# A change to a kernel

A Trainium2 kernel in Tile. Each change is traced through the code before it is run; then its result is given, and at the end why.

## The inputs

From the reference program:

~~~python
D_MODEL = 1024
BATCH = 1
SEQ = 512
DEPTH = 2
GLA_HEADS = 4
GLA_DK = D_MODEL // 2 // GLA_HEADS
GLA_DV = D_MODEL // GLA_HEADS
GLA_GATE_RANK = 16
GLA_TAU = 16.0
GLA_CHUNK = 64
NSA_HEADS = 16
NSA_GROUPS = 4
NSA_HPG = NSA_HEADS // NSA_GROUPS
NSA_HEAD_DIM = D_MODEL // NSA_HEADS
CMP_BLOCK = 32
CMP_STRIDE = 16
CMP_HIDDEN = 256
SLC_BLOCK = 64
SLC_TOP_N = 16
WINDOW = 512
Q_BLOCK = 128
ROPE_THETA = 500000.0
ROT_DIM = NSA_HEAD_DIM // 4
N_EXPERTS = 16
N_EXPERT_GROUPS = 4
EXPERTS_PER_GROUP = N_EXPERTS // N_EXPERT_GROUPS
TOP_K = 2
D_FF_EXPERT = D_MODEL // 4
DN_ALPHA = (2 * DEPTH) ** 0.25
DN_BETA = (8 * DEPTH) ** -0.25
LN_EPS = 1e-5
NEG = -1e30
BIG = 1e30
N_GLA_LAYERS = (DEPTH + 1) // 2
N_NSA_LAYERS = DEPTH // 2
GLA_IN = 2 * GLA_HEADS * GLA_DK + 2 * GLA_HEADS * GLA_DV + GLA_GATE_RANK
NSA_IN = NSA_HEADS * NSA_HEAD_DIM + 6 * NSA_GROUPS * NSA_HEAD_DIM + 3 * NSA_HEADS
kernel_name = 'hybrid_gla_nsa_moe_deepnorm'
_drawn_inputs = setup_inputs
def setup_inputs(seed: int = 0) -> dict:
    key = jax.random.key(seed)
    ks = jax.random.split(key, 20)
    f32 = jnp.float32
    def nrm(k, shape, scale):
        return jax.random.normal(k, shape, f32) * scale
    D = D_MODEL
    nG, nN = N_GLA_LAYERS, N_NSA_LAYERS
    cmp_in = CMP_BLOCK * NSA_HEAD_DIM
    return {
        'x': nrm(ks[0], (BATCH, SEQ, D), 1.0),
        'gla_w_in': nrm(ks[1], (nG, D, GLA_IN), D ** -0.5),
        'gla_w_gate_up': nrm(ks[2], (nG, GLA_GATE_RANK, GLA_HEADS * GLA_DK), GLA_GATE_RANK ** -0.5),
        'gla_b_gate': nrm(ks[3], (nG, GLA_HEADS * GLA_DK), 0.1),
        'gla_norm_g': 1.0 + nrm(ks[4], (nG, GLA_DV), 0.02),
        'gla_w_out': nrm(ks[5], (nG, GLA_HEADS * GLA_DV, D), DN_BETA * (GLA_HEADS * GLA_DV) ** -0.5),
        'nsa_w_in': nrm(ks[6], (nN, D, NSA_IN), D ** -0.5),
        'nsa_w_cmp_k1': nrm(ks[7], (nN, cmp_in, CMP_HIDDEN), cmp_in ** -0.5),
        'nsa_w_cmp_k2': nrm(ks[8], (nN, CMP_HIDDEN, NSA_HEAD_DIM), CMP_HIDDEN ** -0.5),
        'nsa_w_cmp_v1': nrm(ks[9], (nN, cmp_in, CMP_HIDDEN), cmp_in ** -0.5),
        'nsa_w_cmp_v2': nrm(ks[10], (nN, CMP_HIDDEN, NSA_HEAD_DIM), CMP_HIDDEN ** -0.5),
        'nsa_cmp_pe': nrm(ks[11], (nN, CMP_BLOCK, NSA_HEAD_DIM), 0.1),
        'nsa_w_out': nrm(ks[12], (nN, NSA_HEADS * NSA_HEAD_DIM, D), DN_BETA * (NSA_HEADS * NSA_HEAD_DIM) ** -0.5),
        'moe_w_router': nrm(ks[13], (D, N_EXPERTS), D ** -0.5),
        'moe_b_router': nrm(ks[14], (N_EXPERTS,), 0.01),
        'moe_w_gate': nrm(ks[15], (DEPTH, N_EXPERTS, D, D_FF_EXPERT), D ** -0.5),
        'moe_w_up': nrm(ks[16], (DEPTH, N_EXPERTS, D, D_FF_EXPERT), D ** -0.5),
        'moe_w_down': nrm(ks[17], (DEPTH, N_EXPERTS, D_FF_EXPERT, D), DN_BETA * D_FF_EXPERT ** -0.5),
        'ln_g': 1.0 + nrm(ks[18], (DEPTH, 2, D), 0.02),
        'ln_b': nrm(ks[19], (DEPTH, 2, D), 0.02),
    }
def setup_inputs(seed=0):
    import zlib
    import numpy as np
    out = dict(_drawn_inputs(seed))
    spreads = {}
    factors = {'gla_norm_g': 4.232, 'nsa_cmp_pe': 5.331}
    for name, (base, spread) in spreads.items():
        noise = np.random.default_rng([zlib.crc32(name.encode()), seed]).standard_normal(out[name].shape)
        drawn = base * np.exp(spread * noise) if base else spread * noise
        out[name] = __import__('jax').numpy.asarray(drawn.astype(out[name].dtype))
    for name, factor in factors.items():
        out[name] = (out[name] * factor).astype(out[name].dtype)
    return out
~~~

## The kernel

This version passes the check below. Parts that the changes do not touch are left out, as marked.

~~~python
import math
from contextlib import ExitStack, contextmanager
import concourse.bass as bass
import concourse.tile as tile
from concourse import mybir
from concourse._compat import with_exitstack
from concourse.masks import make_identity
F32 = mybir.dt.float32
F16 = mybir.dt.float16
BF16 = mybir.dt.bfloat16
I32 = mybir.dt.int32
U8 = mybir.dt.uint8
AF = mybir.ActivationFunctionType
OP = mybir.AluOpType
AX = mybir.AxisListType
P = 128
D = 1024
KT = 8
NT = 4
S = 512
WS = 64.0
IWS = 1.0 / WS
ALPHA = 4 ** 0.25
EPS = 1e-5
NE = 16
CAP = 96
SLOTS = NE * CAP
GTOP = 16.0
PUMPS = (5, 5, 5, 5, 5, 5, 5, 5, 5, 5, 5, 5, 5, 8, 5, 4, 5, 5, 5, 5)
HI_BY = 'daeeee'
LO_BY = 'pdp'
OUT_POOL = (0, 1), (1, 1), (2, 1)
PRELUDE = ("r0 r1 o0 t2 r2 oa s2 ob rt rs c0 r3 t3 s3 c1 xb",
           "r0 r1 xa o0 t2 oa s2 r2 rt ob rs c0 r3 t3 s3 c1 xb")
ATTN_FILL = {3: (9, 11, 11, 14), 2: (17, 18, 19, 23), 1: (25, 28, 33), 0: (32,)}
AHEAD = 2
HOT_BY = "ddp"
UNIT_BY = "dddppppppp"
NSA_FIRST = (4, 6, 8, 0)
OTT = 1
REST_AT = (0, 2, 3, 4)
CMP_AT = 4
# ... lines 43 to 49 stand in the diff
NSU = 4
NHL = dict(l=4, a=3)
RINGS = "aaallll" * 3 + "aaalllll" * 3 + "aaa", "aaallll" * 7
KEEP = 3
HS = 16.0
HINT = mybir.BranchHintType.__args__[0]
NEG = -1e30
class Trunk:
    def __init__(self, ctx, tc, a, out):
        self.ctx, self.tc, self.nc, self.a, self.out = ctx, tc, tc.nc, a, out
        pool = lambda name, bufs, **kw: ctx.enter_context(tc.tile_pool(name=name, bufs=bufs, **kw))
        self.cst = pool("cst", 1)
        self.wp = pool("wp", 1)
        self.xp = pool("xp", 1)
        self.ps = pool("ps", 8, space=bass.MemoryType.PSUM)
        self.dr = pool("dr", 1, space=bass.MemoryType.DRAM)
        self.ph, self.big, self.na2 = None, None, 0
        self.hl, self.ring, self.unit = dict(l=self.wp), False, 0
        self.queue, self.lazy = [], []
        self.consts()
    @contextmanager
    def phase(self, name, na2=0, **kw):
        old = self.ph, self.big, self.na2
        with self.tc.tile_pool(name=name, bufs=1, reuse_waits="tile", **kw) as p:
            self.ph = p
            if na2:
                self.big, self.na2 = p, na2
            yield
        self.ph, self.big, self.na2 = old
    def table_of(self, func, after=None):
        with self.behind(after):
            self.nc.scalar.activation(self.tmp([P, 1], F32, "warm", 1), self.identf[:, 0:1], func)
    def later(self, *fns):
        self.queue.extend(fns)
    def pump(self, n=None):
        for _ in range(len(self.queue)):
            self.queue.pop(0)()
        n = len(self.lazy) if n is None else min(n, len(self.lazy))
        for _ in range(n):
            self.lazy.pop(0)()
    def drain(self):
        while self.queue or self.lazy:
            self.pump()
    def const(self, shape, dt, name):
        return self.cst.tile(shape, dt, name=name, tag=name)
    def bank(self, dt=F32):
        return self.ps.tile([P, 512] if dt == F32 else [P, 1024], dt, name="bank", tag="bank")
    def xtile(self, name):
        return self.xp.tile([P, D], F32, name=name, tag="x", bufs=5)
    def A2(self, name="A2"):
        return self.big.tile([P, D], F32, name=name, tag="A2", bufs=self.na2)
    def row(self, name):
        return self.xp.tile([P, D], F32, name=name, tag="T", bufs=5)
    def xt_tile(self, name="xt"):
        return self.xp.tile([P, 2, KT, P], F16, name=name, tag="T", bufs=5)
    def tmp(self, shape, dt, tag, bufs=2):
        return self.ph.tile(shape, dt, name=tag, tag=tag, bufs=bufs)
    def consts(self):
        nc, a = self.nc, self.a
        self.identf = self.const([P, P], F32, "identf")
        make_identity(nc, self.identf)
        self.ident = self.const([P, P], F16, "ident")
        nc.vector.tensor_copy(self.ident, self.identf)
        self.small = {}
    def load_small(self, group, pool):
        src = self.a["small_" + group]
        sm = pool.tile(list(src.shape), F32, name="small_" + group, tag="small_" + group)
        self.nc.sync.dma_start(sm, src)
        o = 0
        for name, n in SMALL[group]:
            self.small[name] = sm[:, o:o + n]
            o += n
    def bcast(self, name, row, n, pool=None, tag=None):
        t = (pool or self.cst).tile([P, n], F32, name=tag or name, tag=tag or name)
        self.nc.sync.dma_start(t, bass.AP(tensor=row.tensor, offset=row.offset, ap=[[0, P], [1, n]]))
        return t
    def ln_params(self, i):
        r = []
        for n in ("lng", "lnb"):
            row = self.a[n][i:i + 1]
            t = self.xp.tile([P, D], F32, name=n, tag="ln", bufs=2)
            self.nc.sync.dma_start(t, bass.AP(tensor=row.tensor, offset=row.offset, ap=[[0, P], [1, D]]))
            r.append(t)
        return r
    def fetch(self, src, slot=None, eng=None, spare=False, cuts=1, each=None):
# ... lines 135 to 138 left out
            st = self.wb.tile([P, 2048], F32, name="wsu", tag="wsu", bufs=NSU)
        else:
            st = self.wp.tile([P, 2048], F32, name="wst", tag="wst", bufs=NST)
# ... lines 142 to 147 left out
    def split(self, unit, after=(), eng=None, each=None):
        nc = self.nc
        st, slot = unit
        hl = self.hl[slot].tile([P, 2, 2048], F16, name="wh" + slot, tag="wh" + slot, bufs=NHL[slot])
        with self.behind(*after):
            for c in range(WCH):
                if each:
                    each(c)
                s = slice(c * 2048 // WCH, (c + 1) * 2048 // WCH)
                self.hi_ins = nc.scalar.activation(hl[:, 0, s], st[:, s], AF.Copy, scale=WS)
                if eng is None:
                    nc.vector.scalar_tensor_tensor(hl[:, 1, s], st[:, s], WS, hl[:, 0, s], op0=OP.mult, op1=OP.subtract)
                else:
                    eng.tensor_scalar(st[:, s], st[:, s], WS, 1.0, op0=OP.mult, op1=OP.mult)
                    eng.tensor_sub(hl[:, 1, s], st[:, s], hl[:, 0, s])
        return hl[:, 0], hl[:, 1]
    def fetch_aside(self, src, slot="l"):
        t = self.hl["a"].tile([P, 2, 2048], F16, name="wha", tag="wha", bufs=NHL["a"])
        st = t.rearrange("p i n -> p (i n)").bitcast(F32)
        self.nc.sync.dma_start(st, src)
        return st, slot
    def load_unit(self, src, after=(), slot=None, eng=None, spare=False, cuts=1, by=None):
        return self.split(self.fetch(src, slot, eng, spare, cuts), after, by)
    def fetch_to(self, n):
        for u in range(self.fetched, min(n, 3 * NE)):
            src = self.a["moe"][self.layer, u // 3, u % 3]
            self.st[u] = self.fetch(src, spare=(u - self.base) % (NST + NSU) >= NST)
            self.fetched += 1
    def take(self, n, after=(), eng=None):
        for u in range(self.taken, min(self.taken + n, 3 * NE)):
            self.W[u // 3].append(self.split(self.st.pop(u), after, eng))
# ... lines 179 to 202 left out
    def hilo(self, hi, lo, src):
        self.hi_ins = self.nc.scalar.activation(hi, src, AF.Copy)
# ... lines 205 to 228 left out
    def load_x_rows(self):
        self.x = []
        for t in range(NT):
            self.x.append(self.xtile(f"x{t}"))
# ... lines 233 to 280 left out
    def finish_out(self, store):
# ... lines 282 to 291 left out
        after = None
        for pair in ((0, 1), (2, 3)):
# ... lines 294 to 308 left out
            after = V.scalar_tensor_tensor(b, mean, -1.0, z, op0=OP.mult, op1=OP.mult)
# ... lines 310 to 322 left out
    def sum_last(self, t, full=False):
        self.bns[t] = self.tmp([P, 2, 6], F32, "bn", 4)
        out = []
        for n in range(2):
# ... lines 327 to 334 left out
            out.append(ps)
# ... lines 336 to 370 left out
    def turn(self, t):
        self.xT[t] = self.transpose_split(self.x[t], f"xt{t}")
        self.turned = self.hi_ins
# ... lines 374 to 382 left out
    def gla(self):
# ... lines 384 to 396 left out
        def x_in(c):
            xs.append(self.xtile("xs"))
# ... lines 399 to 406 left out
        wq = [self.split(unit, each=x_split), None]
# ... lines 408 to 421 left out
        wq[1] = self.split(unit2)
        gl = self.tmp([P, S], F32, "glow", 1)
        with self.behind(self.hi_ins):
# ... lines 425 to 442 left out
        for h in range(4):
# ... lines 444 to 446 left out
            E.append((a2[:, :S], a2[:, S:]))
            Z.append(z)
        def gates():
# ... lines 450 to 460 left out
            for h in range(4):
# ... lines 462 to 468 left out
                dec.append(d)
# ... lines 470 to 507 left out
        for h in range(4):
# ... lines 509 to 511 left out
            if h == 2:
                self.queue.pop(0)()
# ... lines 514 to 540 left out
        def heads(p):
# ... lines 542 to 546 left out
            for h in range(4):
# ... lines 548 to 567 left out
                pos.append(po)
# ... lines 569 to 577 left out
        for u in range(8):
            if u + 2 < 8:
                wv.append(self.load_unit(W[6 + u]))
# ... lines 581 to 616 left out
        self.before = self.const([P, P], F16, "before")
        nc.vector.tensor_scalar(self.before, jp, 0.0, None, op0=OP.is_gt)
# ... lines 619 to 741 left out
    def moe(self, layer, xT, ahead=()):
# ... lines 743 to 757 left out
        def collect(e, ts):
            oh, banks = part[e]
            for half in range(2):
                if ts[0] == self.order[0]:
                    banks.append(self.bank())
# ... lines 763 to 808 left out
        for name in PRELUDE[layer].split():
# ... lines 810 to 820 left out
        def up(e):
            wg, wu, _ = self.W[e]
            xh, oh = XH.pop(e)
# ... lines 824 to 846 left out
        def down(e):
            wd = self.W[e][2]
            hh, gs = part_e.pop(e)
            if e >= NE - KEEP:
                yh = self.row("yh").bitcast(F16).rearrange("p (i d) -> p i d", i=2)
                self.yh.append(yh)
# ... lines 853 to 892 left out
    def dense_moe(self, layer, xT, gm, ci):
        nc, tc, a = self.nc, self.tc, self.a
        load = nc.values_load(ci[0:1, 0:1], min_val=0, max_val=2 * S)
        with tc.If(load > CAP, label=f"dense{layer}"):
            dm = self.tmp([P, NT, NE], F32, "rt_dm", 1)
            nc.vector.tensor_scalar(dm, gm, IWS / HS, None, op0=OP.mult)
            with tc.For_i(0, NE, 1) as e:
                buf = self.row("dw")
                st, hl = buf[:, :512], buf[:, 512:].bitcast(F16).rearrange("p (i n) -> p i n", i=2)
                def load_piece(i, c):
                    src = a["moe"][layer, bass.ds(e, 1), i].rearrange("o p f -> (o p) f")
# ... lines 904 to 913 left out
                for i in range(2):
# ... lines 915 to 925 left out
                    gu.append(b)
# ... lines 927 to 993 left out
    def nsa_proj(self, first, PT):
# ... lines 995 to 1047 left out
        waiting, self.kc = [], False
# ... lines 1049 to 1163 left out
        def maxima(g):
# ... lines 1165 to 1200 left out
            for t in range(NT):
                for b in range(2):
                    for h1 in range(0, 4, (4, 4, 2, 2)[t]):
                        self.lazy.append(lambda t=t, b=b, h1=h1: part(t, b, h1))
# ... lines 1205 to 1207 left out
            else:
                waiting.append(rest)
# ... lines 1210 to 1254 left out
        by = lambda i: nc.gpsimd if UNIT_BY[i] == "p" else None
        ws = [self.load_unit(srcs[i], eng=nc.gpsimd, by=by(i)) for i in range(2)]
        gates()
        for i, r in enumerate(run):
            ws.append(self.load_unit(srcs[i + 2], eng=None if i else nc.gpsimd, by=by(i + 2)))
# ... lines 1260 to 1265 left out
        ws.append(self.load_unit(srcs[9], by=by(9)))
# ... lines 1267 to 1273 left out
    def nsa_attn(self, T, pool, early, rest, kcA, kcB, vc, kA, kB, V, VF, qA, qB, gate):
# ... lines 1275 to 1278 left out
        def split(hi, lo, src, ps=None, share=False):
            i = cnt[0]
            cnt[0] += 1
            how = HI_BY[i % len(HI_BY)]
            if how == "e" and ps is not None:
                self.exp_ins = nc.scalar.activation(hi, ps, AF.Exp)
            elif how in "ea":
                nc.scalar.activation(hi, src, AF.Copy)
            else:
                nc.vector.tensor_copy(hi, src)
            if share and ps is not None and LO_BY[i % len(LO_BY)] == "p":
                nc.gpsimd.tensor_sub(lo, src, hi)
            else:
                nc.vector.tensor_sub(lo, src, hi)
        def cmp_scores(t):
# ... lines 1294 to 1306 left out
            split(pch[:, 0], pch[:, 1], pc)
            return pch
        def scores(t, g, b):
            ph = self.wp.tile([P, 4, 2, S], F16, name="ph", tag="wst", bufs=NST)
            for j in range(t, -1, -1):
# ... lines 1312 to 1322 left out
                if not exact:
                    split(ph[:, j, 0], ph[:, j, 1], pf, None if j == t else st, t == NT - 1)
            return ph
        def pv(t, g, b, ph):
            ob = self.bank()
            for h in range(4):
                hs = slice(h * P, (h + 1) * P)
                o0 = ob[:, h * 65:(h + 1) * 65]
                exact = t < NT - 1
                if exact:
                    pf = ph[:, t].rearrange("p i q -> p (i q)").bitcast(F32)
                    nc.tensor.matmul(o0, pf[:, hs], VF[b][t][:, g], start=True, stop=(t == 0))
                last = t if exact else t + 1
                for j in range(last):
                    nc.tensor.matmul(o0, ph[:, j, 0, hs], V[b][j][:, g, 0:65], start=(j == 0 and not exact), stop=False)
                    nc.tensor.matmul(o0[:, :64], ph[:, j, 0, hs], V[b][j][:, g, 65:129], start=False, stop=False)
                    nc.tensor.matmul(o0, ph[:, j, 1, hs], V[b][j][:, g, 0:65], start=False, stop=(j == last - 1))
            return ob
        def cmp_pv(g, pch):
            gs = slice(g * 32, (g + 1) * 32)
            ob = self.bank()
            for h in range(4):
                hs = slice(h * P, (h + 1) * P)
                o0 = ob[:, h * 65:(h + 1) * 65]
                nc.tensor.matmul(o0, pch[gs, 0, hs], vc[gs, 0:65], start=True, stop=False, tile_position=(g * 32, 0))
                nc.tensor.matmul(o0[:, :64], pch[gs, 0, hs], vc[gs, 65:129], start=False, stop=False,
                                 tile_position=(g * 32, 0))
                nc.tensor.matmul(o0, pch[gs, 1, hs], vc[gs, 0:65], start=False, stop=True, tile_position=(g * 32, 0))
            return ob
        def combine(t, g, i, ob, o, first):
            cf = T([P, 4], "ocf", F32, 4)
            den = ob[:, 64:260:65]
            if i == 0:
                nc.vector.tensor_scalar(cf, den, 1e-30, None, op0=OP.max)
                den = cf
            nc.vector.reciprocal(cf, den)
            nc.vector.tensor_mul(cf, cf, gate[:, t, g * 4:(g + 1) * 4, i])
            og = o[:, g * 256:(g + 1) * 256].rearrange("p (h d) -> p h d", h=4)
            v = ob[:, :260].rearrange("p (h d) -> p h d", h=4)[:, :, 0:64]
            cb = cf[:, :, None].to_broadcast([P, 4, 64])
            if first:
                nc.vector.tensor_mul(og, v, cb)
            else:
                tt = T([P, 4, 64], "ott", F32, OTT)
                nc.vector.tensor_mul(tt, v, cb)
                (nc.gpsimd if t else nc.vector).tensor_add(og, og, tt)
        order = [(3, g, b) for b in range(2) for g in range(4)]
        order += [(t, g, b) for t in (2, 1, 0) for g in range(4) for b in range(2)]
        pch, o, ph = {}, {}, {}
        def begin(i):
            if i < len(order):
                t, g, b = order[i]
                if g == 0 and b == 0:
                    if t < 3:
                        pch[t] = cmp_scores(t)
                    o[t] = self.row("o")
                ph[i] = scores(t, g, b)
        fill, moe_first = [], []
        begin(0)
        begin(1)
        for i, (t, g, b) in enumerate(order):
            begin(i + 2)
            if i in REST_AT:
                for j in range(REST_AT.count(i)):
                    rest[0]()
                    rest = rest[1:]
            if t < 3 and b == 0:
                combine(t, g, 0, cmp_pv(g, pch[t]), o[t], True)
            combine(t, g, 1 + b, pv(t, g, b, ph.pop(i)), o[t], t == 3 and b == 0)
            self.pump()
            if i == REST_AT[-1]:
                self.drain()
                ph_, self.ph = self.ph, pool
                early.close()
                self.hl["a"] = self.ctx.enter_context(self.tc.tile_pool(name="wa1", bufs=1, side="right",
                                                                        reuse_waits="tile"))
                self.ph = ph_
                self.out_proj_begin([], *self.ln_params(2))
                units = [self.fetch_aside(self.a["nsa_out"][u]) for u in range(3)]
            if i in SPLIT_AT:
                by = SPLIT_BY[SPLIT_AT.index(i)]
                self.op[0].append(self.split(units.pop(0), (), nc.gpsimd if by == "p" else None))
# ... lines 1405 to 1411 stand in the diff
                pch[3] = cmp_scores(3)
            if i == 7:
                for h in range(4):
                    combine(3, h, 0, cmp_pv(h, pch[3]), o[3], False)
            for f in [f for f in fill if f[0] <= i]:
                fill.remove(f)
                f[1]()
            if i == len(order) - 3:
                self.moe_ahead(1, moe_first)
            if g == 3 and b == 1:
                def tr(t=t):
                    self.oT[t] = self.transpose_split(o[t], f"oT{t}")
                at = ATTN_FILL[t]
                fill.append((at[0], tr))
                if t:
                    fill.append((at[1], lambda t=t: self.out_proj(t, 0)))
                    fill.append((at[2], lambda t=t: self.out_proj(t, 1, False)))
                if t > 1:
                    fill.append((at[3], lambda t=t: self.finish(t)))
        self.table_of(AF.Silu, self.exp_ins)
        for _, f in fill:
            f()
            self.pump()
        self.order = [3, 2, 1, 0]
SMALL = {
    "gla": [("gl", 128), ("gbg", 4)],
    "base": [("wr", 128), ("pe", 16), ("rc", 64), ("rs", 64), ("cc", 16), ("cs", 16)],
    "ng": [("ng", 384)],
    "nsa": [("w2k", 128), ("w2v", 128)],
}
@with_exitstack
def trunk_kernel(ctx: ExitStack, tc: tile.TileContext, a, out, stage=99):
    nc = tc.nc
    m = Trunk(ctx, tc, a, out)
    for layer in range(2):
        if layer == 0:
            with m.phase("gla", 8):
                with m.phase("glap"):
                    g = m.gla()
                m.load_x_rows()
                m.clear_last()
                wa = tc.tile_pool(name="wa0", bufs=1, side="right", reuse_waits="tile")
                m.hl["a"] = wa.__enter__()
                with m.phase("glao"):
                    m.out_proj_begin([m.load_unit(a["gla_out"][u]) for u in range(4)], *m.ln_params(0))
                    m.gla_out(*g)
        else:
            if stage < 2:
                break
            with m.phase("nsa"):
                m.nsa(first)
        if stage >= 2 * layer + 1:
            with tc.tile_pool(name=f"wb{layer}", bufs=1, reuse_waits="tile") as m.wb, m.phase(f"moe{layer}"):
                first = m.moe(layer, m.xT, () if layer else [a["nsa_in"][u] for u in NSA_FIRST])
        if layer == 0:
            wa.__exit__(None, None, None)
    m.ph = m.cst
    def store(t, h):
        nc.sync.dma_start(out[t * P:(t + 1) * P, h * 512:h * 512 + 512], m.x[t][:, h * 512:h * 512 + 512])
    if stage not in (1, 3, 99):
        for t in range(NT):
            store(t, 0)
            store(t, 1)
        return
    m.finish_out(store)
def layout(inputs):
    import numpy as np
    f = {k: np.ascontiguousarray(np.asarray(v)) for k, v in inputs.items()}
    def units(w):
        n = w.shape[1] // 256
        return np.ascontiguousarray(w.reshape(KT, P, n, 256).transpose(2, 1, 0, 3).reshape(n, P, 2048))
    def rows(w):
        return np.ascontiguousarray(w.reshape(-1, P, w.shape[1]).transpose(1, 0, 2).reshape(P, -1))
    gw = f["gla_w_in"][0]
    nw = f["nsa_w_in"][0]
    x = f["x"][0]
    half = 8
    inv = np.power(np.float32(500000.0), -np.arange(half, dtype=np.float32) * np.float32(2.0 / 16)).astype(np.float32)
    pos = np.arange(S, dtype=np.float32)
    ang = pos[:, None] * inv[None, :]
    ce = np.tile(np.append(np.arange(31) * 16 + 31, 0), 4).astype(np.float32)
    cang = ce[:, None] * inv[None, :]
    two = lambda t, sign=1: np.concatenate([sign * t, t], axis=1)
    tk = lambda t: t.reshape(NT, P, 2 * half).transpose(1, 0, 2).reshape(P, NT * 2 * half)
    pe = f["nsa_cmp_pe"][0]
    parts = {
        "gl": rows(gw[:, 2048:2064]), "gbg": f["gla_b_gate"][0].reshape(4, P).T, "wr": rows(f["moe_w_router"]),
        "ng": rows(nw[:, 2560:2608]), "w2k": rows(f["nsa_w_cmp_k2"][0]), "w2v": rows(f["nsa_w_cmp_v2"][0]),
        "pe": pe.reshape(16, 2, 64).transpose(1, 2, 0).reshape(P, 16),
        "rc": tk(two(np.cos(ang))), "rs": tk(two(np.sin(ang), -1)),
        "cc": two(np.cos(cang)), "cs": two(np.sin(cang), -1),
    }
    small = {f"small_{g}": np.concatenate([np.asarray(parts[n], np.float32) for n, _ in v], axis=1)
             for g, v in SMALL.items()}
    c1 = lambda w: np.ascontiguousarray(w.reshape(16, P, 2, P).transpose(2, 1, 0, 3).reshape(2, P, 2048))
# ... lines 1507 to 1509 left out
    arrays = {
        "x": x, "xT": rows(np.ascontiguousarray(x.T)), **small,
        "gla_in": np.concatenate([units(gw[:, :2048]), units(gw[:, 2064:])]),
        "gla_gu": f["gla_w_gate_up"][0], "gla_ng": f["gla_norm_g"], "gla_out": units(f["gla_w_out"][0]),
        "lng": f["ln_g"].reshape(4, D), "lnb": f["ln_b"].reshape(4, D),
        "br": f["moe_b_router"].reshape(1, NE), "moe": np.stack([gu(wg), gu(wu), dn], axis=2),
        "nsa_in": units(nw[:, :2560]), "nsa_out": units(f["nsa_w_out"][0]),
# ... lines 1517 to 1530 left out
~~~

## The check

Each version is built for the chip and then run in the instruction-level simulator with its race detector on. The run must end, and the outputs must be finite and agree with the reference within bounds. A version can fail by a data race, a semaphore race, a deadlock, NaN or inf, wrong values, a read of memory that it has not written, or a refusal by the build. The simulator fills memory that was never written with NaN and refuses most reads of bytes that still belong to an earlier tile. Tile gives a tile its slot at its first write; tiles of one tag take their slots in the order in which the code first writes them, while other ready work may be reordered; a deadlock over slots is found when the kernel is built.

## Change 1, to the kernel above

~~~diff
--- before.py
+++ after.py
@@ -43,7 +43,7 @@
 SPLIT_AT = (5, 6, 8, 11)
 SPLIT_BY = 'dddd'
 STAGE_AT = 14
-AHEAD_AT = 18, 20
+AHEAD_AT = 18, 20, 23
 WCH = 4
 NB = 12
 NST = 3
@@ -1405,7 +1405,7 @@
                 if i == SPLIT_AT[0]:
                     units.append(self.fetch_aside(self.a["nsa_out"][3]))
             if i == STAGE_AT:
-                units = [self.fetch_aside(self.a["moe"][1, 0, u], "a") for u in range(2)]
+                units = [self.fetch_aside(self.a["moe"][1, 0, u], "a") for u in range(3)]
             if i in AHEAD_AT:
                 moe_first.append(self.split(units.pop(0)))
             if i == CMP_AT:
~~~

### Trace

1. Hunks in order.
   - Hunk 1: `AHEAD_AT` goes from `18, 20` to `18, 20, 23`, so `moe_first.append(self.split(units.pop(0)))` runs three times.
   - Hunk 2: at `i == STAGE_AT` (14), the range goes from 2 to 3. This adds one `fetch_aside(self.a["moe"][1, 0, u], "a")`, with one more tile of tag "wha" and one more DMA. No PSUM bank, hand-written semaphore or new tag is involved.

2. Index of the added source. `a["moe"]` is stacked as gate, up, down on axis 2, and `fetch_to` reads it with `u % 3`. So `[1, 0, 2]` is expert 0's down unit, inside the array. The destination is a `[P, 2, 2048]` F16 tile, which is 8192 bytes per partition. Bitcast to F32 it gives 2048 columns, the same as the other units. The address closes.

3. Does each pop find an entry? `order` has 8 + 3·4·2 = 32 entries, so i runs from 0 to 31.
   - At i = 4, which is `REST_AT[-1]`, three output-projection units are fetched.
   - At i = 5 one is popped and a fourth appended; the pops at 6, 8 and 11 then empty the list.
   - At i = 14 `units` is rebound to three entries, and the pops at 18, 20 and 23 leave 2, 1 and 0.
   
   In Python nothing runs dry. `moe_ahead(1, moe_first)` comes at i = 29, after all three. Its body is left out, so its treatment of a third pair is not decided here.

4. Which slots does "wha" have? `bufs=NHL["a"]` and `NHL = dict(l=4, a=3)` give three slots. The pool is `wa1`, assigned to `self.hl["a"]` at i = 4. Both kinds of tile use that pool and tag:
   - the staging tile: `t = self.hl["a"].tile([P, 2, 2048], F16, name="wha", tag="wha", bufs=NHL["a"])`;
   - the split result for slot "a": `hl = self.hl[slot].tile([P, 2, 2048], F16, name="wh" + slot, tag="wh" + slot, bufs=NHL[slot])`, where `"wh" + "a"` is "wha" again.

5. Is anything left in "wha" at i = 14? The four `nsa_out` units were staged there, but `fetch_aside` returned its default slot "l", so their splits wrote to "whl". Each staging tile ends with the last read of its split. The fourth fetch at i = 5 follows the split of unit 0 and inherits that slot. After the split at i = 11 all three slots can become free, so the three fetches at 14 can all get a slot.

6. The old count, as a control. Staged s0 and s1 hold two slots. At 18 the split of s0 writes h0 into the third slot. Its last reads of s0 free that slot, and at 20 the split of s1 writes h1 there. The peak is three of three, which is consistent with the constant.

7. The new count. At 14, s0, s1 and s2 are first written by the DMAs, so all three slots are held. At 18, `split` of s0 asks for h0 in "wha", a fourth tile. The first write is `nc.scalar.activation(hl[:, 0, s], st[:, s], AF.Copy, scale=WS)` at c = 0, columns 0 to 511. It needs a slot. Which of the three can be released before it?
   - s0 is read by the c = 0 activation itself, by `nc.vector.scalar_tensor_tensor(hl[:, 1, s], st[:, s], WS, hl[:, 0, s], ...)`, and by chunks 1 to 3. The vector read needs h0's high half, so it cannot precede h0.
   - s1 is read only by the split at 20, whose h1 is first written after h0 in the same tag.
   - s2 is read only by the split at 23, whose h2 comes after h1.
   
   Every release waits on a reader that needs h0 or a later tile of the tag.

8. Can reordering avoid it by putting h0 ahead of s2's DMA? First writes within one tag follow code order: s0, s1, s2, h0, h1, h2. The DMA of s2 is traced at i = 14 and h0 at i = 18, so h0 cannot overtake it. Reordering other ready work releases none of the three.

9. Could `reuse_waits="tile"` or the chunking loosen this? Chunking with `WCH = 4` splits the instructions, but `hl` and `st` are each one tile. A tile is released after all its accessors, so even finishing a chunk of s0 would not yield a slot.

10. Remaining places. The third split uses Scalar and Vector with SBUF operands, as the first two do, and `eng` is None, so no engine rule newly arises. The pool's size is unchanged because `bufs` stays 3, so no space sum grows.

11. Weighing. One fault was found, and it is certain on every schedule: h0 waits for a slot that only its own split, or later ones, can release. A question about the unseen `moe_ahead` is left open. The forecast is a slot deadlock on tag "wha", met when the kernel is built.

Verdict before the run: it deadlocks (chance of passing: 3 in 100).

### Result

The version deadlocked.

~~~text
DeadlockException: Deadlock detected!
Tile wha_11629 (needed by I-11630, InstActivation from kernel.py::157) is waiting for a slot of tag 'wha' (without tag= or offset=, a tile's tag is its name) of pool 'wa1' (bufs=3); all of that tag's slots are held by wha_11375, wha_11377, wha_11379.
Tile wsu_13630 (needed by I-13631, InstDMACopy from kernel.py::146) is waiting for a slot of tag 'wsu' (without tag= or offset=, a tile's tag is its name) of pool 'wb1' (bufs=4); all of that tag's slots are held by wsu_12395, wsu_12397, wsu_12399, wsu_12401.
Tile ohe_14019 (needed by I-14020, InstTensorScalarPtr from kernel.py::757) is waiting for a slot of tag 'ohe' (without tag= or offset=, a tile's tag is its name) of pool 'moe1' (bufs=4); all of that tag's slots are held by ohe_12608, ohe_12612, ohe_13545, ohe_13782.
Tile wst_13012 (needed by I-13013, InstDMACopy from kernel.py::146) is waiting for a slot of tag 'wst' (without tag= or offset=, a tile's tag is its name) of pool 'wp' (bufs=3); all of that tag's slots are held by wst_12260, wst_12262, wst_12769.
If the tiles on a line above must be live at the same time, raise bufs= for their tag or give some of them another tag.
  line 1527, in kernel: with tile.TileContext(nc) as tc:
~~~

## Trying a fix

Step 7 found this fault. The waiting wha_11629 is h0, the write at kernel.py::157; wha_11375, wha_11377 and wha_11379 are s0, s1 and s2, filling bufs=3 of pool wa1. The 'wsu', 'ohe' and 'wst' lines likely only queue behind it. Staging s2 in another tag leaves h0 its slot.

~~~diff
--- before.py
+++ after.py
@@ -1406,5 +1406,9 @@
                     units.append(self.fetch_aside(self.a["nsa_out"][3]))
             if i == STAGE_AT:
-                units = [self.fetch_aside(self.a["moe"][1, 0, u], "a") for u in range(3)]
+                units = [self.fetch_aside(self.a["moe"][1, 0, u], "a") for u in range(2)]
+            if i == AHEAD_AT[-1]:
+                down_st = self.wp.tile([P, 2048], F32, name="wst", tag="wst", bufs=NST)
+                nc.sync.dma_start(down_st, self.a["moe"][1, 0, 2])
+                units.append((down_st, "a"))
             if i in AHEAD_AT:
                 moe_first.append(self.split(units.pop(0)))
~~~

Tag "wha" now holds s0, s1, h0; h1 takes the slot of s0 and h2 that of s1. At i = 23 the down unit's "wst" tile waits only for ph[23], which pv has already read in code order, and its split releases it before ph[26]. No pool grows. The trace reached the scheduler, so the unpacking of W[0] accepts three pairs. The risk is the unseen ring and fetch counts of moe_ahead, now shifted by one unit. Chance of passing: 74 in 100.

The patched version passed the check.

The run confirms that the build finds an order with the down unit staged in "wst" and that the outputs agree; the patched version was not run on a chip. The patch cures the fault and keeps three splits ahead. It gives up the third fetch at `STAGE_AT`, now issued at i = 23 just before its split. That `moe_ahead` hands the pairs to `W[0]` and that its counts shift by one were guesses at left-out lines.

## Why change 1 failed

A tile's first write needs a free slot among its tag's `bufs`, and the check above states that first writes within a tag follow code order. So some holder must be releasable without the waiting tile or a later one. `range(2)` protected these lines before the change: it left one of three slots for the first result, and each split then freed a staged tile for the next.

On a chip. The build stops while the instructions are being ordered, so no program exists and nothing reaches a chip.

The trace in hindsight. Step 7 decided it, with step 8 closing the escape by reordering. Step 6 holds too, and so does step 5's emptying of the tag by 11: four fetches against four pops.

The result settles that chunking and `reuse_waits="tile"` in step 9 did not release a slot. Step 3 left open how `moe_ahead` treats a third pair. The failing build traced the Python code to its end, `moe_ahead` included, and stopped only when the `TileContext` closed; the patched version still hands over three pairs and passed.

To carry over. When a change stages more tiles ahead in a tag that also holds the results made from them, count the staged tiles plus the first result against `bufs`. Where the sum is larger, check that some holder can be released without that result or a later tile of the tag.
